# A change to a kernel

A Trainium2 kernel in Tile. Each change is traced through the code before it is run; then its result is given, and at the end why.

## The inputs

From the reference program:

~~~python
D_MODEL = 2048
BATCH = 1
SEQ = 256
DEPTH = 1
HEAD_DIM = 64
N_MIX_HEADS = D_MODEL // HEAD_DIM
A_HEADS = 3 * N_MIX_HEADS // 8
B_GROUPS = N_MIX_HEADS // 4
C_HEADS = N_MIX_HEADS - A_HEADS - B_GROUPS
A_WIDTH = A_HEADS * HEAD_DIM
B_WIDTH = B_GROUPS * HEAD_DIM
C_WIDTH = C_HEADS * HEAD_DIM
D_MIX = A_WIDTH + B_WIDTH + C_WIDTH
DILATED_PATTERNS = ((128, 1), (512, 4), (2048, 16))
BLOCK = 128
REL_BUCKETS = 32
REL_MAX_DISTANCE = 2048
CHUNK = 128
W_LORA = 64
A_LORA = 64
G_LORA = 256
C_LORA = W_LORA + A_LORA + G_LORA
C_IN_COLS = 3 * C_WIDTH + C_LORA
RWKV_GN_EPS = 64e-5
MEM_TOKENS = 256
MEM_HEADS = 4
MEM_HEAD_DIM = 128
MEM_INNER = MEM_HEADS * MEM_HEAD_DIM
D_FF = 5632
CONV_WIDTH = 3
IN_COLS = 3 * A_WIDTH + 2 * B_WIDTH + C_IN_COLS
NORM_EPS = 1e-6
NEG_INF = -1e30
DEPTH_2 = 2
HEAD_DIM_2 = 128
WINDOW = 128
RMS_EPS = 1e-6
NEG_INF_2 = -1e30
SWA_HEADS = 8
SWA_KV_HEADS = 2
SWA_WIDTH = SWA_HEADS * HEAD_DIM_2
SWA_KV_WIDTH = SWA_KV_HEADS * HEAD_DIM_2
def setup_inputs(seed=0):
    out = dict(first_inputs(seed))
    for name, value in second_inputs(seed + 1).items():
        if name != "x":
            out[name + "_2"] = value
    return out
def setup_inputs(seed=0):
    import zlib
    import numpy as np
    out = dict(_drawn_inputs(seed))
    spreads = {}
    factors = {'rwkv_a0': 3.366,
     'rwkv_k_k': 8.0,
     'rwkv_ln_bias': 8.0,
     'ffn_conv_b': 7.701,
     'norm_g_2': 8.0,
     'swa_sink_2': 8.0,
     'mla_q_norm_2': 8.0,
     'mla_w_uq_2': 3.237,
     'mla_kv_norm_2': 8.0,
     'diff_lambda_2': 2.766,
     'diff_subln_2': 8.0,
     'final_norm_2': 2.865}
    for name, (base, spread) in spreads.items():
        noise = np.random.default_rng([zlib.crc32(name.encode()), seed]).standard_normal(out[name].shape)
        drawn = base * np.exp(spread * noise) if base else spread * noise
        out[name] = jnp.asarray(drawn.astype(out[name].dtype))
    for name, factor in factors.items():
        out[name] = (out[name] * factor).astype(out[name].dtype)
    return out
~~~

## The kernel

This version passes the check below. Parts that the changes do not touch are left out, as marked.

~~~python
import math
from contextlib import ExitStack
import numpy as np
import concourse.bass as bass
import concourse.tile as tile
from concourse import mybir
F32 = mybir.dt.float32
F32R = mybir.dt.float32r
I32 = mybir.dt.int32
AF = mybir.ActivationFunctionType
ALU = mybir.AluOpType
AX = mybir.AxisListType
PSUM = bass.MemoryType.PSUM
# ... lines 14 to 83 left out
def pack(W, chunks, name):
# ... lines 85 to 92 left out
    return np.ascontiguousarray(np.concatenate(out))
GC = {}
_o = 0
for _n, _w in (("mem", 16), ("g0", 16), ("g2", 16), ("g4", 16), ("n0", 16), ("n1", 16), ("og", 16),
# ... lines 97 to 99 left out
GCW = _o
def consts():
    c = {}
    i = np.arange(128)
    ident = np.eye(128, dtype=np.float32)
    le = (i[:, None] <= i[None, :])
    lt = (i[:, None] < i[None, :])
    cumm = np.where(le, -0.5 * EM5, 0.5 * EM5).astype(np.float32)
    bi, bj = i[:, None], i[None, :]
    bm = [(bi // b == bj // b) for b in (16, 32)]
    off = [(bi // (2 * b) == bj // (2 * b)) & (bi % (2 * b) >= b) & (bj % (2 * b) < b) for b in (16, 32)]
# ... lines 111 to 117 stand in the diff
    scaled = np.log(np.maximum(d, 1) / half) / np.log(2048 / half)
    large = np.minimum(half + (scaled * (32 - half)).astype(np.int32), 31)
    bucket = np.where(d < half, d, large)
    oh = np.zeros((32, 256), np.float32)
    oh[bucket, np.arange(256)] = 1.0
    c["conehot"] = oh
    cnt = (d <= 128).astype(np.int64) + (d % 4 == 0) + (d % 16 == 0)
    lnc = np.full((12, 384), NEG, np.float32)
    lnc[:, :256] = np.where(cnt > 0, np.log(np.maximum(cnt, 1)), NEG).astype(np.float32)
    c["clnc"] = lnc
    inv = (np.float32(10000.0) ** (-np.arange(0, 64, 2, dtype=np.float32) / np.float32(64))).astype(np.float32)
    c["cinv"] = inv.reshape(1, 32)
    return c
def prep(inp):
    g = lambda k: np.asarray(inp[k])
    a = {}
    x, mem = g("x")[0], g("mem")[0]
    fm = lambda z: np.ascontiguousarray(z.reshape(256, 16, 128).transpose(2, 1, 0))
    a["xT"], a["x"], a["memT"] = fm(x), np.ascontiguousarray(x), fm(mem)
    sg, ng = g("sandwich_gains")[0], g("norm_g_2")
    qn, kn = g("mla_q_norm_2"), g("mla_kv_norm_2")
    og = np.concatenate([g("attn_out_gain")[0], g("sgu_out_gain")[0], np.ones(768, np.float32)])
    col = lambda v: v.reshape(-1, 128).T
    a["gcol"] = np.ascontiguousarray(np.concatenate(
        [col(v) for v in (g("mem_src_gain")[0], sg[0], sg[2], sg[4], ng[0], ng[1], og, qn[0], qn[1], kn[0], kn[1])], axis=1))
    a["grow"] = np.ascontiguousarray(np.stack([sg[1], sg[3], sg[5], g("final_norm_2")]))
# ... lines 144 to 160 left out
    a["mu"] = np.ascontiguousarray(np.concatenate([mu[[j - C0 for j in c]] for c in C_CHUNKS]))
    a["rrow"] = np.ascontiguousarray(np.stack([
        g("rwkv_k_k")[0], g("rwkv_k_a")[0], g("rwkv_r_k")[0].reshape(768), g("rwkv_ln_gain")[0], g("rwkv_ln_bias")[0]]))
    a["wup"] = np.ascontiguousarray(np.concatenate([g("rwkv_w_up")[0], g("rwkv_w0")[0][None]], axis=0))
    a["aup"] = np.ascontiguousarray(np.concatenate([g("rwkv_a_up")[0], g("rwkv_a0")[0][None]], axis=0))
    a["gup"] = np.ascontiguousarray(g("rwkv_g_up")[0].reshape(2, 128, 768).transpose(1, 0, 2))
    a["relb"] = np.ascontiguousarray(g("rel_bias_table"))
    a["sgw"] = np.ascontiguousarray(g("sgu_w")[0].transpose(2, 0, 1))
    a["sgb"] = np.ascontiguousarray(g("sgu_b")[0].T)
    a["sgn"] = np.ascontiguousarray(g("sgu_norm_gain"))
    cw, cb = g("ffn_conv_w")[0], g("ffn_conv_b")[0]
    a["conv"] = np.ascontiguousarray(np.stack([cw[0], cw[1], cw[2], cb]).reshape(4, 88, 128).transpose(2, 1, 0))
    a["pos"] = np.ascontiguousarray(g("positions_2").reshape(1, 256))
    a["sink"] = np.ascontiguousarray(g("swa_sink_2"))
    a["lamp"] = np.ascontiguousarray(g("diff_lambda_2").reshape(2, 256))
    a["subln"] = np.ascontiguousarray(g("diff_subln_2"))
    a.update(consts())
    return a
class Builder:
    def __init__(self, tc, A, out, dbg=None, upto=99):
        self.tc, self.nc, self.A, self.out = tc, tc.nc, A, out
        self.dbg = dbg or {}
        self.upto = upto
        self.flip = 0
        self.wn = 0
        self.pshare = 0
        self.order = None
# ... lines 188 to 193 stand in the diff
        if side:
            kw["side"] = side
        return self.tc.tile_pool(name=name, bufs=bufs, reuse_waits="tile", **kw)
    def dump(self, name, ap):
        if name in self.dbg:
            self.nc.sync.dma_start(self.dbg[name], ap)
    def mark(self, s):
        self.dbg["_m"].append((s, self.nc.next_id())) if "_m" in self.dbg else None
    def bank(self, tag=None):
# ... lines 203 to 209 stand in the diff
        return (self.smp if tag == "sm" else self.sm8).tile([128, 16], F32, tag=tag, name="rs")[:, :w]
    def copy(self, out, in_, eng=None):
        if eng is None:
            self.flip ^= 1
            eng = "a" if self.flip else "v"
        if eng == "a":
# ... lines 216 to 218 left out
    def split(self, h, l, src, eng=None):
        self.nc.scalar.copy(h, src)
        (eng or self.nc.vector).tensor_tensor(out=l, in0=src, in1=h.bitcast(F32), op=ALU.subtract)
    def rsqrt(self, y, h, al=None):
# ... lines 223 to 226 left out
        nc.vector.tensor_scalar(out=t.bitcast(I32), in0=h.bitcast(I32), scalar1=1, scalar2=None, op0=ALU.logical_shift_right)
        nc.vector.tensor_scalar(out=y.bitcast(I32), in0=t.bitcast(I32), scalar1=-1.0, scalar2=float(0x5F3759DF - 2 ** 22 - 2 ** 31), op0=ALU.mult, op1=ALU.add)
# ... lines 229 to 252 left out
    def wload(self, name, ci, gi):
        off, kn, n = woff(name, ci, gi)
        def ring(tag, dt, bufs):
            b2 = self.wbufs2[0 if tag == "wr" else 1]
            i = self.wcount[tag] = self.wcount[tag] + 1
            two = b2 and i * b2 % (bufs + b2) < b2
            return (self.wp2 if two else self.wp).tile([128, 1024], dt, tag=tag, name=tag, bufs=b2 if two else bufs)[:, :kn * n]
        r = ring("wr", F32, 3)
        self.nc.sync.dma_start(r, self.A[name][off:off + 128 * kn * n].rearrange("(p f) -> p f", p=128))
        h, l = ring("wh", F32R, 3), ring("wl", F32R, 3)
        self.wn += 1
        self.split(h, l, r, self.nc.gpsimd if self.wn % 10 < self.pshare else None)
        v = lambda z: z.rearrange("p (k n) -> p k n", k=kn)
        return v(h), v(l)
    def mm3(self, ps, xh, xl, wh, wl, first, last):
        mm = self.nc.tensor.matmul
        mm(ps, xh, wh, start=first, stop=False)
        mm(ps, xh, wl, start=False, stop=False)
        mm(ps, xl, wh, start=False, stop=last)
    def gemm(self, name, chunks, xs, evac, lag=0, pre=None):
        kt, ns, g = WSPEC[name]
        gs = gran(kt, g)
        G = len(gs)
        for ci in chunks:
            self.mark((name, ci))
            n = ns[ci]
            lg = min(lag, G) if ci == chunks[-1] else 0
            ps = [self.ps_acc.tile([128, 512], F32, tag="acc", name="acc")[:, :n] for _ in range(2)]
            order = []
            for i in range(G + lg):
                if i < G:
                    order.append((0, i))
                if i >= lg:
                    order.append((1, i - lg))
            w = {}
            for t, gi in order:
# ... lines 289 to 297 left out
                if gi == G - 1:
# ... lines 299 to 310 left out
    def gcol(self, name):
        o, w = GC[name]
        return self.gc[:, o:o + w]
    def put_T(self, hT, t, k0, src, gain=None, tag=None):
# ... lines 315 to 317 left out
        while i < n:
            g, s = (k0 + i) // 4, (k0 + i) % 4
            m = min(n - i, 4 - s)
            ps = self.bank(tag).rearrange("p (k n) -> p k n", k=4)[:, :m]
            for j in range(m):
                nc.tensor.transpose(ps[:, j], src[:, 128 * (i + j):128 * (i + j) + 128], self.ident)
            h, l = self.hT_tile(hT, t, g)
            if gain is None:
                self.split(h[:, s:s + m], l[:, s:s + m], ps)
            else:
                for j in range(m):
                    gc = gain[:, k0 + i + j:k0 + i + j + 1]
                    nc.scalar.activation(h[:, s + j], ps[:, j], AF.Copy, scale=gc)
                    nc.vector.scalar_tensor_tensor(out=l[:, s + j], in0=ps[:, j], scalar=gc, in1=h[:, s + j].bitcast(F32), op0=ALU.mult, op1=ALU.subtract)
            i += m
    def ssq(self, acc, src, j=None):
        j = self.junk(src) if j is None else j
        self.nc.scalar.activation(j, src, AF.Square, accum_out=acc)
    def junk(self, src):
        return self.tmpp.tile([128, 512], F32, tag="junk", name="junk", bufs=1)[:, :src.shape[1]]
    def col_squares(self, acc, f, pool):
        sq = pool.tile([128, 2, 256], F32, tag="sq" if acc else "sqs", name="sq", bufs=1)
        self.nc.scalar.activation(sq, f, AF.Square)
        if acc:
            self.nc.gpsimd.tensor_tensor(out=acc[0], in0=acc[0], in1=sq, op=ALU.add)
        else:
            acc.append(sq)
    def col_rstd(self, acc):
        ps = self.bank()[:, :2]
        for t in range(2):
            for k in range(2):
                self.nc.tensor.matmul(ps[:, t:t + 1], acc[0][:, k, 128 * t:128 * t + 128], self.one, start=k == 0, stop=k == 1)
        r = self.rstd(ps, D)
        return [r[:, t:t + 1] for t in range(2)]
    def resid(self, t, y, ssy, gain, hT):
        nc = self.nc
        self.mark(('resid', t))
# ... lines 355 to 363 left out
    def run(self):
        nc, tc, A = self.nc, self.tc, self.A
        with ExitStack() as st:
            self.st = st
            E = st.enter_context
            cst = E(self.pool("cst"))
            self.wp = E(self.pool("wp"))
# ... lines 371 to 377 stand in the diff
            self.drp = E(self.pool("dr", 1, DRAM))
            self.gc = cst.tile([128, GCW], F32, name="gc")
            nc.scalar.dma_start(self.gc, A["gcol"])
            one = self.one = cst.tile([128, 1], F32, name="one")
            nc.vector.memset(one, 1.0)
            nc.scalar.copy(one, one)
            self.ident = cst.tile([128, 128], F32, name="ident")
# ... lines 385 to 392 left out
def mixer(B):
    nc, tc, A = B.nc, B.tc, B.A
    mm, tr = nc.tensor.matmul, nc.tensor.transpose
    stt, tt, ts = nc.vector.scalar_tensor_tensor, nc.vector.tensor_tensor, nc.vector.tensor_scalar
    ptt = nc.gpsimd.tensor_tensor
    dr = B.drp
    o_d = dr.tile([2, 128, D], F32, name="od")
    vec_d = dr.tile([12, 384], F32, name="vecd")
    toe_d = dr.tile([12, 128 * 385], F32, name="toed")
# ... lines 402 to 407 stand in the diff
    def A_(tag, shape, bufs=1, name=None):
        return pa.tile([128] + shape, F32, tag=tag, name=name or tag, bufs=bufs)
    def B_(tag, shape, bufs=1, name=None):
        return pb.tile([128] + shape, F32, tag=tag, name=name or tag, bufs=bufs)
# ... lines 412 to 425 stand in the diff
    rs = []
    def ev_c(ci, t, ps):
        n = cns[ci]
        tag = {2: "v01", 5: "v2"}.get(ci, "rk")
        z = A_("rk", [512], 4)[:, :n] if tag == "rk" else B_(tag, [n], 2)
# ... lines 431 to 434 left out
        if t == 0:
            nc.gpsimd.memset(zs[0:1], 0.0)
            off = sum(cns[:ci])
            mub = A_("mub", [512])[:, :n]
            nc.sync.dma_start(mub, A["mu"][off:off + n].unsqueeze(0).to_broadcast([128, n]))
# ... lines 440 to 443 left out
    def mix(ci):
        B.mark(('mix', ci))
# ... lines 446 to 451 left out
    def lora(t):
        B.mark(('lora', t))
        lo = zc[0, t]
        l = A_("sa", [512], 2, "lt")[:, :384]
        nc.scalar.activation(l[:, :64], lo[:, :64], AF.Tanh)
        nc.scalar.activation(l[:, 128:384], lo[:, 128:384], AF.Sigmoid)
        nc.gpsimd.tensor_copy(l[:, 64:128], lo[:, 64:128])
        b = B.bank()
        tr(b[:64, 0:128], l[:, 0:64], B.ident)
        tr(b[:64, 128:256], l[:, 64:128], B.ident)
        tr(b[:, 256:384], l[:, 128:256], B.ident)
        tr(b[:, 384:512], l[:, 256:384], B.ident)
# ... lines 464 to 468 left out
    U = {}
    H4 = [128, 4, 64]
    def hb(ap):
        return ap.unsqueeze(2).to_broadcast(H4)
# ... lines 473 to 475 left out
    def unit_consts(g):
        c = A_("rows", [3, 256])
        nc.scalar.dma_start(c, A["rrow"][:3, 256 * g:256 * g + 256].unsqueeze(0).to_broadcast([128, 3, 256]))
        ln = B_("ln", [2, 256], 2)
        nc.scalar.dma_start(ln, A["rrow"][3:, 256 * g:256 * g + 256].unsqueeze(0).to_broadcast([128, 2, 256]))
        wa = A_("wa", [2, 256])[:65]
        nc.scalar.dma_start(wa[:, 0], A["wup"][:, 256 * g:256 * g + 256])
        nc.scalar.dma_start(wa[:, 1], A["aup"][:, 256 * g:256 * g + 256])
        wg = A_("wg", [2, 256])
        nc.scalar.dma_start(wg, A["gup"][:, :, 256 * g:256 * g + 256])
        rows[g] = (c, wa, wg, ln)
    def pre(t, g):
        B.mark(('pre', t, g))
        u = U[t, g] = {}
        c, wa, wg, _ = rows[g]
        rkz = zc[{0: 1, 1: 3, 2: 4}[g], t]
# ... lines 492 to 509 stand in the diff
        eX = A_("e", [256], 5, "eX")
        stt(out=eX, in0=sw, scalar=EM5, in1=b[:, :256], op0=ALU.mult, op1=ALU.add)
# ... lines 512 to 518 stand in the diff
        nc.vector.tensor_copy(hc, bs[:, :2])
        u["hc"] = hc
        kk = A_("kk", [256])
        tt(out=kk, in0=k, in1=c[:, 0], op=ALU.mult)
        sq = A_("sq", [256])
        nc.scalar.activation(sq, kk, AF.Square)
# ... lines 525 to 530 left out
        tt(out=h4(kk), in0=h4(kk), in1=hb(rc), op=ALU.mult)
        t1 = A_("t1", [256])
        stt(out=t1, in0=a, scalar=1.0, in1=c[:, 1], op0=ALU.subtract, op1=ALU.mult)
        stt(out=k, in0=t1, scalar=1.0, in1=k, op0=ALU.add, op1=ALU.mult)
        tt(out=a, in0=kk, in1=a, op=ALU.mult)
# ... lines 536 to 538 left out
        u["bo"] = B.sm8.tile([128, 16], F32, tag="bo", name="bo")[:, :4]
        nc.vector.tensor_reduce(out=u["bo"], in_=h4(sq), axis=AX.X, op=ALU.add)
        tt(out=eP, in0=r, in1=eP, op=ALU.mult)
        stt(out=eX, in0=kk, scalar=-1.0, in1=eX, op0=ALU.mult, op1=ALU.mult)
        be = (B_("bk", [256], 4, "be") if t == 0 else A_("e", [256], 5, "be"))
        ka = (B_("bk", [256], 4, "ka") if t == 0 else A_("e", [256], 5, "ka"))
# ... lines 545 to 551 stand in the diff
            tr(b1[:, 256 * p + 128:256 * p + 256], eP[:, s], B.ident)
            tr(b2[:, 256 * p:256 * p + 128], be[:, s], B.ident)
            tr(b2[:, 256 * p + 128:256 * p + 256], ka[:, s], B.ident)
        u["art"] = B_(f"art{t}", [2, 256], 1 + t)
        u["bkt"] = B_(f"bkt{t}", [2, 256])
# ... lines 557 to 574 stand in the diff
        for t in range(2):
            for h in range(4):
                s = gd[g][t]
                nc.sync.dma_start(X[32 * t + 8 * h:32 * t + 8 * h + 8].rearrange("p (i j) -> p i j", i=16),
                                  bass.AP(tensor=s.tensor, offset=s.offset + 128 * h, ap=[[16 * 512 + 16, 8], [512, 16], [1, 16]]))
        W = B_("MX", [512], 1)[:64]
        M = B_("M16", [64])[:64]
        def at(a, off, dims):
            return bass.AP(tensor=a.tensor, offset=a.offset + off, ap=[a.ap[0]] + dims)
# ... lines 584 to 605 left out
    def inv(g):
        B.mark(('inv', g))
        def spread(x, n, m, out):
            tt(out=out.rearrange("p h (b j) -> p h b j", j=n), in0=x.unsqueeze(2).to_broadcast([128, 4, 128 // n, n]),
               in1=m.rearrange("p (b j) -> p b j", j=n).unsqueeze(1).to_broadcast([128, 4, 128 // n, n]), op=ALU.mult)
            return out
        def comp(n):
            return B_("cT", [4, 64], 6)[:, :, :n]
        v4 = lambda b, n, o=0: b[:, 4 * n * o:4 * n * (o + 1)].rearrange("p (h j) -> p h j", h=4)
        X, T, TT = [None, None], [None, None], [None, None]
        for t in range(2):
            s = ud[g][t]
# ... lines 618 to 639 stand in the diff
                for h in range(4):
                    mm(Q[:, h], MX[:, h], TT[t][:, h], start=True, stop=True)
                T2, TT2 = comp(2 * n), comp(2 * n)
                nc.scalar.activation(T2[:, :, n:], T[t], AF.Copy, scale=lower[li])
                nc.scalar.activation(TT2[:, :, :n], TT[t], AF.Copy, scale=upper[li])
                stt(out=T2[:, :, :n], in0=T[t], scalar=upper[li], in1=P, op0=ALU.mult, op1=ALU.add)
                stt(out=TT2[:, :, n:], in0=TT[t], scalar=lower[li], in1=Q, op0=ALU.mult, op1=ALU.add)
                T[t], TT[t] = T2, TT2
                if li == 0:
# ... lines 649 to 665 stand in the diff
    def chain(t, g):
# ... lines 667 to 679 stand in the diff
        B.copy(rhs, b[:, :256])
        b = B.bank()
        for h in range(4):
            mm(b[:, 64 * h:64 * h + 64], TT[:, h], rhs[:, 64 * h:64 * h + 64], start=True, stop=True)
        sa = B_("ch", [256], 3, "sav")
        B.copy(sa, b[:, :256])
        if t == 0:
            b = B.bank()
            for h in range(4):
                p, e = h // 2, 64 * (h % 2)
                o = b[e:e + 64, 64 * p:64 * p + 64]
                s = slice(64 * h, 64 * h + 64)
                mm(o, u["be"][:, s], sa[:, s], start=True, stop=False)
                mm(o, u["ka"][:, s], v[:, s], start=False, stop=True)
            ex = B.sm(2)
            tt(out=ex, in0=U[0, g]["hc"], in1=U[1, g]["hc"], op=ALU.add)
            nc.scalar.activation(ex, ex, AF.Exp)
            S = u["S"] = B_("S", [4, 64], 2)
            nc.gpsimd.memset(S, 0.0)
            for e in range(2):
                r = slice(64 * e, 64 * e + 64)
                tt(out=S[r, e::2], in0=b[r, :128].rearrange("p (a n) -> p a n", a=2),
                   in1=ex[r].unsqueeze(2).to_broadcast([64, 2, 64]), op=ALU.mult)
        b = B.bank()
        for h in range(4):
# ... lines 705 to 712 stand in the diff
        nc.scalar.copy(y, b[:, :256])
        m = B.sm(4)
        nc.vector.tensor_reduce(out=m, in_=h4(y), axis=AX.X, op=ALU.add)
        ts(out=m, in0=m, scalar1=-1.0 / 64, scalar2=None, op0=ALU.mult)
        tt(out=h4(y), in0=h4(y), in1=hb(m), op=ALU.add)
        q = B_("yq", [256], 2)
# ... lines 719 to 722 left out
        tt(out=h4(y), in0=h4(y), in1=hb(r), op=ALU.mult)
        q = B_("yq", [256], 2)
        ptt(out=h4(q), in0=h4(v), in1=hb(u["bo"]), op=ALU.mult)
        ptt(out=q, in0=q, in1=ln[:, 1], op=ALU.add)
        tt(out=y, in0=y, in1=ln[:, 0], op=ALU.mult)
        tt(out=y, in0=y, in1=q, op=ALU.add)
        tt(out=y, in0=y, in1=u["g"], op=ALU.mult)
        nc.sync.dma_start(o_d[t, :, 1280 + 256 * g:1536 + 256 * g], y)
        if t == 1:
            B.dump(f"oc{g}", y)
    def rwkv_pre(g):
        unit_consts(g)
        for t in range(2):
# ... lines 736 to 746 stand in the diff
    asm = lambda w: B.sm8.tile([128, 16], F32, tag="asm", name="asm")[:, :w]
    def ev_a(ci, t, ps):
        if ci in (1, 4):
            nh = 8 if ci == 1 else 4
            v = C_(f"va{ci}", [nh, 65], 2)
            nc.scalar.activation(v[:, :, :64], ps.rearrange("p (h d) -> p h d", d=64), AF.Copy, scale=rs[t])
# ... lines 753 to 759 left out
        for j in range(4):
            tr(b[:, 128 * j:128 * j + 128], z[:, 128 * j:128 * j + 128], B.ident)
# ... lines 762 to 765 left out
    def attn(g):
        B.mark(('attn', g))
        for e in range(2):
            bias = C_("bias", [2, 256])
            s = toe_d[4 * g + e:4 * g + e + 1, 127:383]
            nc.scalar.dma_start(bias, bass.AP(tensor=s.tensor, offset=s.offset, ap=[[384, 128], [2 * 128 * 385, 2], [1, 256]]))
            r = slice(64 * e, 64 * e + 64)
            for t in range(2):
# ... lines 774 to 777 left out
                for i in range(2):
                    for kt in range(nk):
                        mm(b[:, i, 128 * kt:128 * kt + 128], qkT[t, g][r, i], qkT[kt, g][r, 2 + i], start=True, stop=True)
# ... lines 781 to 787 left out
                for kt in range(nk):
                    for i in range(2):
                        tr(b[:, 256 * kt + 128 * i:256 * kt + 128 * i + 128], P[:, i, 128 * kt:128 * kt + 128], B.ident)
# ... lines 791 to 793 left out
                for i in range(2):
                    for kt in range(nk):
                        mm(b[:, i], PT[:, kt, i], va[kt, g][:, 2 * i + e], start=kt == 0, stop=kt == nk - 1)
                rc = asm(2)
                nc.vector.reciprocal(out=rc.unsqueeze(2), in_=b[:, :, 64:65])
                o = C_("oa", [2, 64], 2)
                tt(out=o, in0=b[:, :, :64], in1=rc.unsqueeze(2).to_broadcast([128, 2, 64]), op=ALU.mult)
# ... lines 801 to 803 left out
                nc.sync.dma_start(bass.AP(tensor=s.tensor, offset=s.offset, ap=[[D, 128], [128, 2], [1, 64]]), o)
    u_t, g_t = {}, {}
    def sgu(t):
        B.mark(('sgu', t))
# ... lines 808 to 817 left out
        tt(out=g, in0=g, in1=sgn, op=ALU.mult)
        b = abank()
        for h in range(8):
            mm(b[:, 64 * h:64 * h + 64], wc[:, h, :], g[:, 64 * h:64 * h + 64], start=True, stop=True)
        tt(out=g.rearrange("p (h d) -> p h d", h=8), in0=b.rearrange("p (h d) -> p h d", h=8),
           in1=sgb.unsqueeze(2).to_broadcast([128, 8, 64]), op=ALU.add)
        tt(out=g, in0=g, in1=u_t[t], op=ALU.mult)
# ... lines 825 to 831 left out
    def ev_b(ci, t, ps):
        z = gp.tile([128, 512], F32, tag="su" if ci == 0 else "sg", name="sz", bufs=2)
# ... lines 834 to 840 left out
    def load_x(ci, gi):
        f = xp0.tile([128, 2, 256], F32, tag="xf", name="xf")
        k = slice(2 * gi, 2 * gi + 2)
        nc.sync.dma_start(f, A["xT"][:, k, :])
        fg = xp0.tile([128, 2, 256], F32, tag="xg", name="xg")
        tt(out=fg, in0=f, in1=g0[:, k].unsqueeze(2).to_broadcast([128, 2, 256]), op=ALU.mult)
        for t in range(2):
            h, l = B.hT_tile(hT, t, gi // 2)
            i = 2 * (gi % 2)
            B.split(h[:, i:i + 2], l[:, i:i + 2], fg[:, :, 128 * t:128 * t + 128])
        B.col_squares(xst, f, xp0)
    def ev_c0(ci, t, ps):
        if not rs:
            rs.extend(B.col_rstd(xst))
            nc.sync.dma_start(B.ident, A["ident"])
            nc.sync.dma_start(cmat, A["cmat"])
# ... lines 857 to 865 stand in the diff
    lora(1)
    B.gemm("w_c", [1], xs, ev_c)
    mix(1)
    xq.close()
    gq = ExitStack()
    gp = gq.enter_context(B.pool("sgu"))
    wc = gp.tile([128, 8, 128], F32, name="wc")
    sgb = gp.tile([128, 8], F32, name="sgb")
    sgn = gp.tile([128, 512], F32, name="sgn")
    def setup_b():
# ... lines 876 to 882 stand in the diff
        nc.scalar.dma_start(relb, A["relb"])
        nc.scalar.dma_start(oneh, A["conehot"])
        nc.scalar.dma_start(lnc, A["clnc"])
        b = abank()
        mm(b[:12, :256], relb, oneh, start=True, stop=True)
        tt(out=lnc[:, :256], in0=b[:12, :256], in1=lnc[:, :256], op=ALU.add)
        nc.sync.dma_start(vec_d, lnc)
        nc.sync.dma_start(bass.AP(tensor=toe_d.tensor, offset=toe_d.offset, ap=[[128 * 385, 12], [385, 128], [1, 384]]),
                          vec_d.unsqueeze(1).to_broadcast([12, 128, 384]))
    pc = None
    def C_(tag, shape, bufs=1, name=None):
        nonlocal pc
        if pc is None:
            gq.close()
            pc = E(B.pool("at"))
        return pc.tile([128] + shape, F32, tag=tag, name=name or tag, bufs=bufs)
    def gc(*cs):
        for c in cs:
            B.gemm("w_c", [c], xs, ev_c)
            mix(c)
    def ga(*cs):
# ... lines 904 to 916 stand in the diff
    B.xpool = B.st.enter_context(B.pool("xp", side="right"))
    B.wp2 = B.st.enter_context(B.pool("w2", side="right"))
    B.wbufs2 = B.wb2
    B.tmpp = B.st.enter_context(B.pool("tmp", 2, side="right"))
    md = ExitStack()
    p1 = md.enter_context(B.pool("md1", 1, side="right"))
    B.xr = [B.xpool.tile([128, D], F32, name=f"x{t}") for t in range(2)]
    for t in range(2):
        nc.scalar.dma_start(B.xr[t], A["x"][128 * t:128 * t + 128, :])
    kT = p1.tile([128, 4, 256], F32, name="kT")
    vM = p1.tile([128, 2, 512], F32, name="vM")
    ys = [p1.tile([128, D], F32, name=f"y{t}") for t in range(2)]
    ss = [p1.tile([128, 4], F32, name=f"ss{t}") for t in range(2)]
    oT = B.new_hT(hp2)
    ogc = B.gcol("og")
    for c in (3, 4, 0, 1, 2, 5, 6, 7):
        for t in range(2):
# ... lines 934 to 941 left out
            B.put_T(oT, t, 2 * c, ol, ogc if c < 5 else None, "sa" if c < 7 else "sd")
    def gbc(i):
        def f(ci):
            g = p1.tile([128, 512], F32, tag=f"gbc{ci % 2}", name="gbc")
            nc.scalar.dma_start(g, A["grow"][i:i + 1, 512 * ci:512 * ci + 512].to_broadcast([128, 512]))
# ... lines 947 to 963 left out
    B.gemm("w_o", [0, 1, 2, 3], B.xs(oT), post(0, B.gcol("g2"), hT2, rs2, "x1"), lag=B.lag)
    ow.close()
    p2 = md.enter_context(B.pool("md2", 2))
# ... lines 967 to 971 left out
    for g in range(4):
        nc.sync.dma_start(memf[g], A["memT"][:, 4 * g:4 * g + 4, :])
        for k in range(0, 4, 2):
            B.col_squares(mst, memf[g][:, k:k + 2], p2)
        nc.gpsimd.tensor_tensor(out=memf[g], in0=memf[g], in1=gm[:, 4 * g:4 * g + 4].unsqueeze(2).to_broadcast([128, 4, 256]), op=ALU.mult)
    rsm = B.col_rstd(mst)
    cur = {}
    def prep_m(ci, gi):
        h = m3.tile([128, 2, 256], F32R, tag="mh", name="mh")
        l = m3.tile([128, 2, 256], F32R, tag="ml", name="ml")
        B.split(h, l, memf[gi // 2][:, 2 * (gi % 2):2 * (gi % 2) + 2])
# ... lines 983 to 987 left out
    def ev_mkv(ci, t, ps):
        if ci == 0:
            z = p2.tile([128, 512], F32, tag="z", name="mkz")
            nc.scalar.activation(z, ps, AF.Copy, scale=rsm[t])
            b = B.bank()
            for h in range(4):
                tr(b[:, 128 * h:128 * h + 128], z[:, 128 * h:128 * h + 128], B.ident)
            B.copy(kT[:, :, 128 * t:128 * t + 128], q4(b))
# ... lines 996 to 999 left out
    def ev_q(ci, t, ps):
        B.mark(('cross', t))
        z = p2.tile([128, 512], F32, tag="z", name="z")
        r = B.scaled(rs2[t], 128.0 ** -0.5)
        nc.scalar.activation(z, ps, AF.Copy, scale=r)
        b = B.bank()
        for h in range(4):
            tr(b[:, 128 * h:128 * h + 128], z[:, 128 * h:128 * h + 128], B.ident)
        qT = p2.tile([128, 4, 128], F32, tag="qT", name="qT")
        B.copy(qT, q4(b))
        P = p2.tile([128, 4, 256], F32, tag="P", name="P")
        nm, den = B.sm(4), B.sm(4)
        for h2 in range(2):
            b = B.bank().rearrange("p (h n) -> p h n", h=2)
            for e in range(2):
                mm(b[:, e], qT[:, 2 * h2 + e], kT[:, 2 * h2 + e], start=True, stop=True)
# ... lines 1016 to 1024 left out
        for kt in range(2):
            b = B.bank()
            for h in range(4):
                tr(b[:, 128 * h:128 * h + 128], P[:, h, 128 * kt:128 * kt + 128], B.ident)
            pt = p2.tile([128, 4, 128], F32, tag="PT", name="PT")
            B.copy(pt, q4(b))
            PT.append(pt)
        b = q4(B.bank())
        for h in range(4):
            for kt in range(2):
                mm(b[:, h], vM[:, kt, 128 * h:128 * h + 128], PT[kt][:, h], start=kt == 0, stop=kt == 1)
        h_, l_ = B.hT_tile(hO, t, 0)
        B.split(h_, l_, b)
    B.gemm("w_q", [0], B.xs(hT2), ev_q, lag=B.lag)
    B.hT4 = B.new_hT()
    B.rs4 = [None, None]
    B.gemm("w_mo", [0, 1, 2, 3], B.xs(hO), post(1, B.gcol("g4"), B.hT4, B.rs4, "x2"), lag=B.lag)
    md.close()
def ffn(B):
    nc, tc, A = B.nc, B.tc, B.A
    mm, tr = nc.tensor.matmul, nc.tensor.transpose
    with ExitStack() as st:
        E = st.enter_context
        p1 = E(B.pool("ff1", 1))
        act = p1.tile([128, 44, 256], F32, name="act")
        cw = p1.tile([128, 88, 4], F32, name="cw")
        nc.scalar.dma_start(cw, A["conv"])
        u3 = E(B.pool("up3", 3))
        c4 = E(B.pool("up4", 4))
        ax = E(B.pool("ax", 3))
        y1 = E(B.pool("fy", 1))
        us = {}
        def ev(ci, t, ps):
# ... lines 1058 to 1065 left out
            for jp in range(2):
                b = B.bank().rearrange("p (j n) -> p j n", j=2)
                for j in range(2):
                    for tt in range(2):
                        f = 256 * jp + 128 * j
                        tr(b[:, j, 128 * tt:128 * tt + 128], us[tt][:, f:f + 128], B.ident)
# ... lines 1072 to 1089 left out
        def prep_x(ci, gi):
            h = ax.tile([128, 2, 256], F32R, tag="ah", name="ah")
            l = ax.tile([128, 2, 256], F32R, tag="al", name="al")
            B.split(h, l, act[:, 2 * gi:2 * gi + 2])
# ... lines 1094 to 1098 left out
        B.hTl = B.new_hT()
        B.rsl = [None, None]
        def ev2(ci, t, ps):
            B.ssq(ss[t][:, ci:ci + 1], ps)
            c = slice(512 * ci, 512 * ci + 512)
            if t == 0:
                gr[ci] = y1.tile([128, 512], F32, tag="gbc5", name="gbc5", bufs=2)
                nc.scalar.dma_start(gr[ci], A["grow"][2:3, c].to_broadcast([128, 512]))
# ... lines 1107 to 1112 left out
def layer_setup(B):
    nc, A = B.nc, B.A
    stt, tt, ts = nc.vector.scalar_tensor_tensor, nc.vector.tensor_tensor, nc.vector.tensor_scalar
    p0 = B.st.enter_context(B.pool("ly0", 1, side="right"))
    dst = [p0.tile([128, 256], F32, name=f"dst{t}") for t in range(2)]
    dstm = [p0.tile([128, 256], F32, name=f"dstm{t}") for t in range(2)]
    trig = [p0.tile([128, 2, 32], F32, name=f"trig{t}") for t in range(2)]
    nsink = p0.tile([128, 16], F32, name="nsink")
    sink = p0.tile([128, 16], F32, name="sink")
    lam = p0.tile([128, 2], F32, name="lam")
    subl = p0.tile([128, 2, 128], F32, name="subl")
    lam_init = [0.8 - 0.6 * math.exp(-0.3 * l) for l in range(2)]
    with ExitStack() as su:
        s1 = su.enter_context(B.pool("set1", 1))
        posk = s1.tile([128, 256], I32, name="posk")
        posq = s1.tile([128, 2], I32, name="posq")
        nc.scalar.dma_start(posk, A["pos"].to_broadcast([128, 256]))
        nc.scalar.dma_start(posq, A["pos"].rearrange("o (t p) -> p (o t)", p=128), allow_slow_non_contiguous=True)
        inv = s1.tile([128, 32], F32, name="inv")
        nc.scalar.dma_start(inv, A["cinv"].to_broadcast([128, 32]))
        nc.scalar.dma_start(sink, A["sink"].rearrange("l h -> (l h)").unsqueeze(0).to_broadcast([128, 16]))
        ts(out=nsink, in0=sink, scalar1=-1.0, scalar2=None, op0=ALU.mult)
        nc.scalar.dma_start(subl, A["subln"].unsqueeze(0).to_broadcast([128, 2, 128]))
        lp = s1.tile([128, 2, 2, 2, 64], F32, name="lp")
        nc.scalar.dma_start(lp.rearrange("p a b c d -> p (a b c d)"), A["lamp"].rearrange("l n -> (l n)").unsqueeze(0).to_broadcast([128, 512]))
        pr = s1.tile([128, 4, 64], F32, name="pr")
        tt(out=pr.rearrange("p (a b) d -> p a b d", a=2), in0=lp[:, :, :, 0], in1=lp[:, :, :, 1], op=ALU.mult)
# ... lines 1140 to 1145 left out
        nq = s1.tile([128, 2], I32, name="nq")
# ... lines 1147 to 1151 left out
        C2 = 507.0 / 2 ** 18
        C3 = rem - C2
        MAGIC = 12582912.0
        for t in range(2):
            kd = s1.tile([128, 256], I32, tag="kd", name="kd")
            tt(out=kd, in0=posk, in1=nq[:, t:t + 1].to_broadcast([128, 256]), op=ALU.add)
# ... lines 1158 to 1164 left out
            ts(out=ang, in0=inv, scalar1=posf[:, t:t + 1], scalar2=None, op0=ALU.mult)
            for i, sh in ((0, 0.25), (1, 0.0)):
# ... lines 1167 to 1172 left out
                stt(out=q, in0=k, scalar=-C2, in1=q, op0=ALU.mult, op1=ALU.add)
                stt(out=q, in0=k, scalar=-C3, in1=q, op0=ALU.mult, op1=ALU.add)
# ... lines 1175 to 1178 left out
    B.ly = (dstm, dst, trig, sink, nsink, lam, subl, lam_init)
def layers(B):
    dstm, dst, trig, sink, nsink, lam, subl, lam_init = B.ly
    with ExitStack() as st:
        E = st.enter_context
        p1 = E(B.pool("ly1", 1))
        p2 = E(B.pool("ly2", 2))
        p3 = E(B.pool("ly3", 3))
        p4 = E(B.pool("ly4", 4))
        p8 = E(B.pool("ly8", 8))
        hT, rs = B.hTl, B.rsl
        for l in range(2):
            hT, rs = layer(B, l, hT, rs, p1, p2, p3, p4, p8, dstm, dst, trig, sink, nsink, lam, subl, lam_init[l])
def layer(B, l, hT, rs, p1, p2, p3, p4, p8, dstm, dst, trig, sink, nsink, lam, subl, lam_init):
    nc, A = B.nc, B.A
    mm, tr = nc.tensor.matmul, nc.tensor.transpose
    stt, tt, ts = nc.vector.scalar_tensor_tensor, nc.vector.tensor_tensor, nc.vector.tensor_scalar
# ... lines 1196 to 1198 left out
    b2 = lambda b: b.rearrange("p (h n) -> p h n", h=2)
    tk = lambda t: slice(128 * t, 128 * t + 128)
    def transposes(src, blocks):
        b = B.bank()
        for i, j in enumerate(blocks):
            tr(b[:, 128 * i:128 * i + 128], src[:, 128 * j:128 * j + 128], B.ident)
        return b
    cqh = p1.tile([128, 3, 256], F32R, tag="cqh", name="cqh")
    cql = p1.tile([128, 3, 256], F32R, tag="cql", name="cql")
    ckh = p1.tile([128, 2, 256], F32R, tag="ckh", name="ckh")
    ckl = p1.tile([128, 2, 256], F32R, tag="ckl", name="ckl")
    rp = [p1.tile([128, 5, 64], F32, tag=f"rp{t}", name="rp") for t in range(2)]
    def lat(z, n, t, gain, H, L, f):
        B.mark(('lat', t))
# ... lines 1213 to 1219 left out
        tt(out=tmp, in0=b, in1=gain.unsqueeze(2).to_broadcast([128, nk, 128]), op=ALU.mult)
        B.split(H[:, :, tk(t)], L[:, :, tk(t)], tmp)
    def ev0(ci, t, ps):
        z = p2.tile([128, 512], F32, tag="z", name="z")
# ... lines 1224 to 1232 left out
    akT = p1.tile([128, 2, 256], F32, tag="akT", name="akT")
    aV = [p1.tile([128, 256], F32, tag=f"aV{t}", name="aV") for t in range(2)]
    def ev_akv(ci, t, ps):
        z = p2.tile([128, 512], F32, tag="z", name="z")
# ... lines 1237 to 1241 left out
    qnT = p1.tile([128, 4, 256], F32, tag="qnT", name="qnT")
    knT = p1.tile([128, 4, 256], F32, tag="knT", name="knT")
    qrT = [p1.tile([128, 2, 128], F32, tag=f"qrT{t}", name="qrT") for t in range(2)]
    krT = p1.tile([128, 256], F32, tag="krT", name="krT")
    vM = [p2.tile([128, 512], F32, tag="V", name="vM") for t in range(2)]
    wq = [B.wload(f"w_uqn{l}", 0, g) for g in range(2)]
    for h2 in range(2):
        b = b2(B.bank())
# ... lines 1250 to 1256 left out
    for t in range(2):
        b = B.bank()
# ... lines 1259 to 1262 left out
    for h2 in range(2):
        b = b2(B.bank())
# ... lines 1265 to 1270 left out
    for t in range(2):
        b = B.bank()
# ... lines 1273 to 1275 left out
    for t in range(2):
        ro = p2.tile([128, 6, 64], F32, tag="ro", name="ro")
        tm = p2.tile([128, 5, 32], F32, tag="rtm", name="rtm")
        cosb = trig[t][:, 0].unsqueeze(1).to_broadcast([128, 5, 32])
        sinb = trig[t][:, 1].unsqueeze(1).to_broadcast([128, 5, 32])
        x1, x2 = rp[t][:, :, :32], rp[t][:, :, 32:]
        tt(out=ro[:, :5, :32], in0=x1, in1=cosb, op=ALU.mult)
        tt(out=tm, in0=x2, in1=sinb, op=ALU.mult)
        tt(out=ro[:, :5, :32], in0=ro[:, :5, :32], in1=tm, op=ALU.subtract)
        tt(out=ro[:, :5, 32:], in0=x1, in1=sinb, op=ALU.mult)
        tt(out=tm, in0=x2, in1=cosb, op=ALU.mult)
        tt(out=ro[:, :5, 32:], in0=ro[:, :5, 32:], in1=tm, op=ALU.add)
# ... lines 1288 to 1291 left out
    def pv(P, t, vs):
        PT = []
        for kt in range(2):
            b = B.bank()
            for h in range(4):
                tr(b[:, tk(h)], P[:, h, tk(kt)], B.ident)
# ... lines 1298 to 1300 left out
        b = b4(B.bank())
        for h in range(4):
            for kt in range(2):
                mm(b[:, h], PT[kt][:, h], vs(kt, h), start=kt == 0, stop=kt == 1)
        return b
    osec = {}
    def mla(t):
        B.mark(('mla', t))
        P = p2.tile([128, 4, 256], F32, tag="P", name="P")
        nm, den = B.sm(4), B.sm(4)
        for e in range(2):
            b = b2(B.bank())
            r = slice(64 * e, 64 * e + 64)
            for p in range(2):
                h = 2 * p + e
                mm(b[:, p], qnT[:, h, tk(t)], knT[:, h], start=True, stop=False)
                mm(b[:, p], qrT[t][r, p], krT[r], start=False, stop=True)
# ... lines 1318 to 1325 left out
        tt(out=b4(o), in0=b, in1=rc.unsqueeze(2).to_broadcast([128, 4, 128]), op=ALU.mult)
        osec[t, 2] = o
    aqT = {}
    def ev_aq(ci, t, ps):
        z = p2.tile([128, 512], F32, tag="z", name="z")
# ... lines 1331 to 1354 left out
        tt(out=es, in0=nm, in1=sink[:, 8 * l + 4 * c:8 * l + 4 * c + 4], op=ALU.add)
        nc.scalar.activation(es, es, AF.Exp)
        tt(out=den, in0=den, in1=es, op=ALU.add)
# ... lines 1358 to 1361 left out
        tt(out=b4(o), in0=b, in1=rc.unsqueeze(2).to_broadcast([128, 4, 128]), op=ALU.mult)
# ... lines 1363 to 1388 left out
    def diff(t):
# ... lines 1390 to 1392 left out
        for h2 in range(2):
            bs = [b2(B.bank()) for _ in range(2)]
# ... lines 1395 to 1426 left out
        tt(out=b4(o), in0=b4(o), in1=r.unsqueeze(2).to_broadcast([128, 4, 128]), op=ALU.mult)
        tt(out=b4(o), in0=b4(o), in1=subl[:, l].unsqueeze(1).to_broadcast([128, 4, 128]), op=ALU.mult)
# ... lines 1429 to 1440 left out
        tt(out=o, in0=o, in1=g, op=ALU.mult)
# ... lines 1442 to 1452 left out
        tt(out=x, in0=ps, in1=x, op=ALU.add)
# ... lines 1454 to 1488 left out
~~~

## The check

Each version is built for the chip and then run in the instruction-level simulator with its race detector on. The run must end, and the outputs must be finite and agree with the reference within bounds. A version can fail by a data race, a semaphore race, a deadlock, NaN or inf, wrong values, a read of memory that it has not written, or a refusal by the build. The simulator fills memory that was never written with NaN and refuses most reads of bytes that still belong to an earlier tile. Tile gives a tile its slot at its first write; tiles of one tag take their slots in the order in which the code first writes them, while other ready work may be reordered; a deadlock over slots is found when the kernel is built. The race detector takes semaphore waits and drains, with what follows from them, as order. Queue order serves between TensorE's matmuls and transposes, except in the row-tile case below; on another engine it does not order a compute instruction's write after an earlier compute instruction's read, whatever the distance. It also counts as data races, when nothing orders them, two engines on one PSUM bank and 32-partition quadrant, reads included; two matmuls from different row tiles of one tiling mode into one bank and quadrant; and two Pool instructions in which different Q7 cores both read or both write the same 16 partitions, the cores being counted from each operand's start partition. A wait on an engine's compute instruction covers its earlier compute instructions. Most reads of SBUF or PSUM bytes last written under another tensor's name are refused, padding included.

## Change 1, to the kernel above

~~~diff
--- before.py
+++ after.py
@@ -111,7 +111,7 @@
     half = [bi % (2 * b) < b for b in (16, 32)]
     c["ident"] = ident
     c["cmat"] = np.ascontiguousarray(np.concatenate(
-        [z.astype(np.float32) for z in [cumm] + bm + off + [z.T for z in off] + [lt, le, bi % 16 == bj[:, :16]] +
+        [z.astype(np.float32) for z in [cumm] + bm + off + [z.T for z in off] + [le, lt, le, bi % 16 == bj[:, :16]] +
          half + [~z for z in half]], axis=1))
     d = 255 - np.arange(256)
     half = 16
@@ -188,6 +188,8 @@
         self.wbufs2 = (0, 0)
         self.wb2 = (0, 1)
         self.lag = 2
+        self.prio = {}
+        self.psb = {"acc": 2, "sd": 2, "sa": 2, "sp": 2}
         self.wcount = {"wr": 0, "wh": 0, "wl": 0}
     def pool(self, name, bufs=1, space=None, side=None):
         kw = {} if space is None else {"space": space}
@@ -203,7 +205,7 @@
         if tag is None:
             tag = self.pscyc[self.psn % len(self.pscyc)]
             self.psn += 1
-        return self.ps_sd.tile([128, 512], F32, tag=tag, name=tag, bufs={"sd": 3, "sa": 2}[tag])
+        return self.ps_sd.tile([128, 512], F32, tag=tag, name=tag, bufs=self.psb[tag])
     def sm(self, w=4):
         return self.smp.tile([128, 16], F32, tag="sm", name="sm")[:, :w]
     def rtile(self, tag, w):
@@ -371,7 +373,7 @@
             self.hp = E(self.pool("hp", 8))
             self.smp = E(self.pool("sm", 20))
             self.sm8 = E(self.pool("sm8", 8))
-            self.ps_acc = E(self.pool("acc", 3, PSUM))
+            self.ps_acc = E(self.pool("acc", self.psb["acc"], PSUM))
             self.ps_sd = E(self.pool("sd", 1, PSUM))
             self.pscyc = ("sd",)
             self.psn = 0
@@ -402,6 +404,7 @@
     gd = [dr.tile([2, 128, 512], F32, name=f"gd{g}") for g in range(NG)]
     ud = [dr.tile([2, 4 * 2048], F32, name=f"ud{g}") for g in range(NG)]
     abank = lambda: B.bank("sa")
+    pbank = lambda: B.bank("sp")
     rw = ExitStack()
     E = rw.enter_context
     pa, pb = E(B.pool("rwa")), E(B.pool("rwb"))
@@ -412,14 +415,14 @@
     hT = B.new_hT()
     xs = B.xs(hT)
     g0 = B.gcol("g0")
-    cmat = B_("cmat", [9 * 128 + 20])
+    cmat = B_("cmat", [10 * 128 + 20])
     cm = lambda i, n=1: cmat[:, 128 * i:128 * (i + n)]
-    msk = cm(7, 2)
-    rep16 = cmat[:, 9 * 128:9 * 128 + 16]
-    upper = [cmat[:, 9 * 128 + 16 + i:9 * 128 + 17 + i] for i in range(2)]
-    lower = [cmat[:, 9 * 128 + 18 + i:9 * 128 + 19 + i] for i in range(2)]
-    gmask = msk.bitcast(I32).unsqueeze(1).to_broadcast([128, 2, 256])
-    Gs = [B_(f"G{i}", [4, 4, 128]) for i in range(2)]
+    rep16 = cmat[:, 10 * 128:10 * 128 + 16]
+    upper = [cmat[:, 10 * 128 + 16 + i:10 * 128 + 17 + i] for i in range(2)]
+    lower = [cmat[:, 10 * 128 + 18 + i:10 * 128 + 19 + i] for i in range(2)]
+    amask, bmask = cm(8).bitcast(I32), cm(7, 3).bitcast(I32)
+    GA = [B_(f"GA{t}", [4, 128]) for t in range(2)]
+    GB = [B_(f"GB{t}", [4, 3, 128]) for t in range(2)]
     hv = B_("hv", [1])
     cns = WSPEC["w_c"][1]
     zc = {}
@@ -492,18 +495,18 @@
         r, k = rkz[:, :256], rkz[:, 256:512]
         v = zc[2, t][:, 256 * g:256 * g + 256] if g < 2 else zc[5, t]
         u["v"] = v
-        b = B.bank()
+        b = pbank()
         mm(b[:, :256], lT[t][:, 0], wa[:, 0], start=True, stop=True)
         mm(b[:, 256:], lT[t][:, 1], wa[:, 1], start=True, stop=True)
         sa = A_("sa", [512], 2)
         nc.scalar.activation(sa, b, AF.Sigmoid)
         sw, a = sa[:, :256], sa[:, 256:]
-        b = B.bank()
+        b = pbank()
         mm(b[:, :256], gT[t][:, 0], wg[:, 0], start=True, stop=False)
         mm(b[:, :256], gT[t][:, 1], wg[:, 1], start=False, stop=True)
         u["g"] = B_("gS", [256], 4)
         nc.scalar.copy(u["g"], b[:, :256])
-        b = B.bank()
+        b = pbank()
         mm(b[:, :256], cm(0), sw, start=True, stop=True)
         eP = A_("e", [256], 5, "eP")
         eN = A_("e", [256], 5, "eN")
@@ -512,7 +515,7 @@
         nc.scalar.activation(eP, b[:, :256], AF.Exp)
         nc.scalar.activation(eN, b[:, :256], AF.Exp, scale=-1.0)
         nc.scalar.activation(eX, eX, AF.Exp)
-        bs = B.bank()
+        bs = pbank()
         for p in range(2):
             mm(bs[:, p:p + 1], sw[:, 128 * p:128 * p + 128], hv, start=True, stop=True)
         hc = B.sm8.tile([128, 16], F32, tag="hc", name="hc")[:, :2]
@@ -545,7 +548,7 @@
         tt(out=be, in0=a, in1=eN, op=ALU.mult)
         tt(out=ka, in0=k, in1=eN, op=ALU.mult)
         u["be"], u["ka"] = be, ka
-        b1, b2 = B.bank(), B.bank()
+        b1, b2 = pbank(), pbank()
         for p in range(2):
             s = slice(128 * p, 128 * p + 128)
             tr(b1[:, 256 * p:256 * p + 128], eX[:, s], B.ident)
@@ -557,18 +560,25 @@
         nc.scalar.copy(u["art"], b1.rearrange("p (a n) -> p a n", a=2))
         nc.vector.tensor_copy(u["bkt"], b2.rearrange("p (a n) -> p a n", a=2))
     q4 = lambda b: b.rearrange("p (h n) -> p h n", h=4)
-    def gram(t, g):
-        B.mark(('gram', t, g))
-        u = U[t, g]
-        G = u["G"] = Gs[t]
-        art, bkt = u["art"], u["bkt"]
+    def gram_a(t, g):
+        B.mark(('gram_a', t, g))
+        art, bkt = U[t, g]["art"], U[t, g]["bkt"]
+        for e in range(2):
+            r = slice(64 * e, 64 * e + 64)
+            b = pbank()[:, :256].rearrange("p (a n) -> p a n", a=2)
+            for p in range(2):
+                mm(b[:, p], bkt[r, p, :128], art[r, p, :128], start=True, stop=True)
+            nc.vector.copy_predicated(GA[t][:, e::2], amask.unsqueeze(1).to_broadcast([128, 2, 128]), b)
+        nc.sync.dma_start(gd[g][t].rearrange("p (h n) -> p h n", h=4), GA[t])
+    def gram_b(t, g):
+        B.mark(('gram_b', t, g))
+        art, bkt = U[t, g]["art"], U[t, g]["bkt"]
         for h in range(4):
-            p, e = h // 2, 64 * (h % 2)
-            b = B.bank()
-            mm(b[:, :256], bkt[e:e + 64, p, :128], art[e:e + 64, p], start=True, stop=True)
-            mm(b[:, 256:], bkt[e:e + 64, p, 128:], art[e:e + 64, p], start=True, stop=True)
-            nc.vector.copy_predicated(G[:, h].rearrange("p (a c) n -> p a (c n)", a=2), gmask, b.rearrange("p (a n) -> p a n", a=2))
-        nc.sync.dma_start(gd[g][t].rearrange("p (h n) -> p h n", h=4), G[:, :, 0, :])
+            p, r = h // 2, slice(64 * (h % 2), 64 * (h % 2) + 64)
+            b = B.bank()[:, :384]
+            mm(b[:, :128], bkt[r, p, :128], art[r, p, 128:], start=True, stop=True)
+            mm(b[:, 128:], bkt[r, p, 128:], art[r, p], start=True, stop=True)
+            nc.vector.copy_predicated(GB[t][:, h].rearrange("p a n -> p (a n)"), bmask, b)
     def base16(g):
         B.mark(('base16', g))
         X = B_("X16", [256])[:64]
@@ -618,22 +628,21 @@
             T[t], TT[t] = comp(16), comp(16)
             nc.sync.dma_start(TT[t], bass.AP(tensor=s.tensor, offset=s.offset, ap=[[16, 128], [2048, 4], [1, 16]]))
             X[t] = spread(TT[t], 16, cm(1), B_("X", [4, 128], 2))
-            b = v4(B.bank(), 16)
+            b = v4(pbank(), 16)
             for h in range(4):
                 mm(b[:, h], X[t][:, h], rep16, start=True, stop=True)
             nc.scalar.copy(T[t], b)
         for li, n in enumerate((16, 32)):
             for t in range(2):
-                G = U[t, g]["G"]
                 Gm = B_("Gm", [4, 128], 2)
-                nc.gpsimd.tensor_tensor(out=Gm, in0=G[:, :, 0], in1=cm(5 + li).unsqueeze(1).to_broadcast([128, 4, 128]), op=ALU.mult)
-                b = v4(B.bank(), n)
+                nc.gpsimd.tensor_tensor(out=Gm, in0=GA[t], in1=cm(5 + li).unsqueeze(1).to_broadcast([128, 4, 128]), op=ALU.mult)
+                b = v4(pbank(), n)
                 for h in range(4):
                     mm(b[:, h], Gm[:, h], T[t][:, h], start=True, stop=True)
                 M = comp(n)
                 nc.scalar.copy(M, b)
                 MX = spread(b, n, cm(3 + li), q4(B_("MX", [512], 1)))
-                b = B.bank()
+                b = pbank()
                 P, Q = v4(b, n), v4(b, n, 1)
                 for h in range(4):
                     mm(P[:, h], X[t][:, h], M[:, h], start=True, stop=True)
@@ -649,17 +658,16 @@
                     X[t] = spread(TT2, 32, cm(2), B_("X", [4, 128], 2))
         lo, hi = slice(0, 64), slice(64, 128)
         for t in range(2):
-            G = U[t, g]["G"]
             F = U[t, g]["TT"] = B_("TF", [4, 128], 2)
             nc.gpsimd.tensor_copy(F[lo, :, lo], TT[t][lo])
             nc.gpsimd.tensor_copy(F[hi, :, hi], TT[t][hi])
             nc.gpsimd.memset(F[hi, :, lo], 0.0)
-            b = v4(B.bank(), 64)
+            b = v4(pbank(), 64)
             for h in range(4):
-                mm(b[:, h], G[lo, h, 0], T[t][lo, h], start=True, stop=True)
+                mm(b[:, h], GA[t][lo, h], T[t][lo, h], start=True, stop=True)
             M = comp(64)
             nc.scalar.copy(M[hi], b[hi])
-            b = v4(B.bank(), 64)
+            b = v4(pbank(), 64)
             for h in range(4):
                 mm(b[lo, h], M[hi, h], TT[t][hi, h], start=True, stop=True)
             nc.scalar.copy(F[lo, :, hi], b[lo])
@@ -667,13 +675,13 @@
         B.mark(('chain', t, g))
         u = U[t, g]
         ln = rows[g][3]
-        G, TT, v, art = u["G"], u["TT"], u["v"], u["art"]
+        G, TT, v, art = GB[t], u["TT"], u["v"], u["art"]
         S = U[0, g].get("S")
         b = B.bank()
         for h in range(4):
             p = h // 2
             o = b[:, 64 * h:64 * h + 64]
-            mm(o, G[:, h, 2], v[:, 64 * h:64 * h + 64], start=True, stop=t == 0)
+            mm(o, G[:, h, 1], v[:, 64 * h:64 * h + 64], start=True, stop=t == 0)
             if t:
                 mm(o, art[:, p, :128], S[:, h], start=False, stop=True)
         rhs = B_("ch", [256], 3, "rhs")
@@ -705,8 +713,8 @@
             p = h // 2
             o = b[:, 64 * h:64 * h + 64]
             s = slice(64 * h, 64 * h + 64)
-            mm(o, G[:, h, 1], sa[:, s], start=True, stop=False)
-            mm(o, G[:, h, 3], v[:, s], start=False, stop=t == 0)
+            mm(o, G[:, h, 0], sa[:, s], start=True, stop=False)
+            mm(o, G[:, h, 2], v[:, s], start=False, stop=t == 0)
             if t:
                 mm(o, art[:, p, 128:], S[:, h], start=False, stop=True)
         y = B_("y", [256], 2)
@@ -736,11 +744,11 @@
             pre(t, g)
     def rwkv_gram(g):
         for t in range(2):
-            gram(t, g)
+            gram_a(t, g)
         base16(g)
-    def rwkv_out(g):
-        inv(g)
+    def rwkv_chain(g):
         for t in range(2):
+            gram_b(t, g)
             chain(t, g)
     qkT, va = {}, {}
     ssa = [B.sm8.tile([128, 16], F32, tag="rs", name="ssa")[:, :6] for _ in range(2)]
@@ -857,9 +865,9 @@
         ev_c(ci, t, ps)
     B.gemm("w_c", [0], xs, ev_c0, pre=load_x)
     B.pshare = 5
-    for G in Gs:
-        nc.gpsimd.memset(G, 0.0)
-        nc.gpsimd.tensor_copy(G[:, :, 0, :], B.ident.unsqueeze(1).to_broadcast([128, 4, 128]))
+    for t in range(2):
+        nc.gpsimd.memset(GB[t], 0.0)
+        nc.gpsimd.tensor_copy(GA[t], B.ident.unsqueeze(1).to_broadcast([128, 4, 128]))
     nc.vector.memset(hv, -0.5 * EM5)
     mix(0)
     lora(0)
@@ -876,7 +884,7 @@
         nc.scalar.dma_start(wc, A["sgw"])
         nc.scalar.dma_start(sgb, A["sgb"])
         nc.scalar.dma_start(sgn, A["sgn"].to_broadcast([128, 512]))
-        tt(out=wc, in0=wc, in1=msk[:, 128:].unsqueeze(1).to_broadcast([128, 8, 128]), op=ALU.mult)
+        tt(out=wc, in0=wc, in1=cm(7).unsqueeze(1).to_broadcast([128, 8, 128]), op=ALU.mult)
         relb = gp.tile([32, 12], F32, name="relb")
         oneh = gp.tile([32, 256], F32, name="oneh")
         lnc = gp.tile([12, 384], F32, name="lnc")
@@ -904,13 +912,14 @@
         B.gemm("w_a", cs, xs, ev_a)
     def gb(*cs):
         B.gemm("w_b", cs, xs, ev_b)
-    F = dict(C=gc, A=ga, B=gb, p=rwkv_pre, g=rwkv_gram, o=rwkv_out, t=attn, s=setup_b)
-    for w in (B.order or "C2 s p0 g0 C3 p1 o0 g1 B01 C45 p2 o1 g2 A01 t0 o2 A2 t1 A34 t2").split():
-        F[w[0]](*map(int, w[1:]))
+    F = dict(C=gc, A=ga, B=gb, p=rwkv_pre, g=rwkv_gram, i=inv, c=rwkv_chain, t=attn, s=setup_b)
+    for w in (B.order or "C2 s p0 g0 C3 p1 i0 g1 c0 B01 C45 p2 i1 g2 c1 A01 t0 i2 A2 t1 c2 A34 t2").split():
+        with tc.high_priority(offset=B.prio.get(w[0], 0)):
+            F[w[0]](*map(int, w[1:]))
     B.pshare = 0
     B.mark(('end', 0))
     rw.close()
-    B.pscyc = ("sd", "sa", "sd", "sa", "sd")
+    B.pscyc = ("sd", "sa", "sp")
     ow = ExitStack()
     hp2 = ow.enter_context(B.pool("hp2", 8))
     s2 = ow.enter_context(B.pool("ol", 2))
~~~

### Trace

1. Hunks in order.
 - `cmat` constant: mask blocks `[lt, le]` become `[le, lt, le]`, so 128 more columns.
 - `__init__`: `prio = {}` and `psb`, 2 banks for each of acc, sd, sa, sp.
 - `bank`: bufs read from `psb`. `ps_acc`: bufs 3 to 2.
 - `mixer`: `pbank` (tag sp); `cmat` width 1300; `rep16`, `upper`, `lower` move by 128; `Gs` gives way to `GA[t]` [4,128] and `GB[t]` [4,3,128].
 - `pre`, `inv`: sd banks become sp banks, G block 0 becomes `GA`.
 - `gram` splits into `gram_a` (sp, writes GA and `gd`) and `gram_b` (sd, writes GB). `gram_b` is called in `rwkv_chain`.
 - `chain`: G indices 2,1,3 become 1,0,2.
 - Initialisation of GA/GB; the `wc` mask is `cm(7)`; new order string; `tc.high_priority`; later `pscyc` is sd, sa, sp.

2. Constant layout. Blocks: cumm 0, bm 1–2, off 3–4, off.T 5–6, le 7, lt 8, le 9, then 16 columns from 1280, half at 1296 and 1297, ~half at 1298 and 1299. `rep16` is 1280:1296, `upper` starts 1296, `lower` 1298, width 10*128+20 = 1300. `cm(1)`…`cm(6)` do not move. The causal mask of `wc` was `msk[:,128:]` = le; `cm(7)` is le. The layout agrees.

3. PSUM count: 2+2+2+2 = 8 banks of 2 KiB; before 3+3+2 = 8. One `gemm` chunk opens two acc tiles, which is exactly the new count. The next chunk's t=0 tile waits for the earlier evacuation. Those evacuations write tiles such as `rk` (4 slots): C0 and C1 fill four, C3 takes the two that `lora` ends, C4 the two that `pre(.,0)` ends. No evacuation waits for a later chunk's accumulator in the printed lines.

4. SBUF: `Gs` was 2*4*4*128*4 = 16384 bytes per partition. GA is 2*2048 = 4096, GB is 2*6144 = 12288, together 16384. `cmat` adds 512 bytes. Small growth, no sum needed.

5. `gram_a` arithmetic. Head h = 2p+e. For e=0, `GA[t][:, e::2]` is heads 0 and 2, with p = 0, 1 from rows 0:64; for e=1 heads 1 and 3 from rows 64:128. Data is `bkt[r,p,:128]` against `art[r,p,:128]`, the old block 0. `amask` is `cm(8)` = lt, as old block 0 used. Out, mask and data are all [128,2,128]. Unmasked places keep the identity from `tensor_copy(GA[t], B.ident...)`, written before the first `gram_a`. The DMA to `gd` sees [128,4,128] on both sides.

6. `gram_b` arithmetic. Columns 0:128 are be against the r half (old block 1, le), 128:256 ka against a (old block 2, lt), 256:384 ka against r (old block 3, le). `bmask` = `cm(7,3)` is le, lt, le. `chain` reads block 1 where it read 2, 0 where 1, 2 where 3. Masked-out places are zero from `memset(GB[t], 0.0)`. The match is exact.

7. Are different row tiles in one bank? `gram_a` takes one bank per e, and both its matmuls use the same 64 rows. `gram_b` takes one bank per head. On reuse, head 2 waits for head 0's `copy_predicated`, which waited for its matmuls. In the last part of `inv`, each bank gets only rows `lo` or only `hi`. The Trainium skill's PSUM page requires ordering between row tiles of one tiling mode in one bank and quadrant; the intervening read supplies it.

8. Lifetimes: does `gram_b` read tiles already reused? `bkt0`, `bkt1` and `art0` have one slot; `art1` has two. The order is "p0 g0 C3 p1 i0 g1 c0", so `pre(0,1)` names new `art0` and `bkt0` before `gram_b(0,0)` reads the old ones. A release depends on all accessors, so the new write waits for `gram_b(0,0)`. Stale data is excluded; the question is a cycle.

9. First wait: `pre(0,1)`. `b1` and `b2` fill both sp slots while copies into `art0` and `bkt0` wait. `gram_b(0,0)` needs old `art`, `bkt`, `bmask`, `GB[0]` and sd banks. The sd tiles earlier in code are those of `lora`, finished without `p1`. So it can run ahead as ready work, four tiles through two slots, each freed by its `copy_predicated`. The copies then proceed. Had `gram_b` used sp, this would have closed a cycle; it uses `B.bank()` with `pscyc = ("sd",)`.

10. Second wait: `pre(1,1)`. `art1` has a second slot, so `b1` is copied out and frees one sp slot. `bkt1` waits for `gram_b(1,0)`, and `b2` holds the other. `gram_b(1,0)` takes sd tiles after `chain(0,0)`, which needs `TT` from `inv(0)`, which needs sp tiles after `b2`. Does `inv(0)` run on one sp slot? The first `b` is read into T and freed; in the loop, `b` is read into `M` and `MX`, then the P/Q bank is opened and reads only SBUF copies; the last two banks go one after another through `M[hi]`. Never two live. Slots come from a free pool, so one is enough. `inv(0)` needs `ud[0]` and GA of g=0, both ready.

11. Does `chain(0,0)` need anything of group 1? It needs GB[0], TT, v, be and ka of t=0 (`bk`, 4 slots, two per group), `hc` of both t of g=0, `bo` of t=0, `ln` of g=0, ch, S, y, yq and sm. None follows `bkt1`. `u["g"]` has 4 slots: two groups of two. After it `gram_b(1,0)` runs and `bkt1` is freed. The left-out lines of `base16` could take an sd bank ahead of `gram_b`; the printed ones show only SBUF and DRAM tiles.

12. Next trip: `p2` waits on `gram_b(0,1)`, whose sd tiles follow `chain(1,0)`; that finishes from `inv(0)`. `art1` for g=2 takes the slot freed by `chain(1,0)`. `pre(1,2)` repeats step 10 with `inv(1)`; TF's two slots are free after `chain(.,0)`. For the last, `i2`, `c2` have no later `pre`. No cycle here.

13. Overwrites: `gram_a(t,1)` comes after `inv(0)` in code, and `chain` no longer reads GA. `gram_b(t,1)` writes GB[t] after `chain(t,0)`. Tile orders both. The Pool `Gm` multiply has SBUF operands only, so no illegal PSUM use.

14. Later phases: cycling sd, sa, sp with two slots each allows six consecutive live banks; `diff` opens two at once. `high_priority(offset=0)` from an empty `prio` changes order at most, not data dependence; its code is not printed.

15. Weighing: values, masks, sizes and banks agree. The riskiest new access is `gram_b`'s late read of single-slot `bkt1` across `p1`; it closes through `1 + t` slots for `art`, which leaves `inv(0)` one sp bank, and through sd for `gram_b`. The residual risk is a build deadlock if the scheduler were less free. The forecast is a pass.

Verdict before the run: it passes the check (chance of passing: 71 in 100).

### Result

The version passed the check.

## Why change 1 passed

A near version failed with a data race:

~~~text
PsumBankConflict: PSUM bank conflict (core 0): PE WRITE(sp_944) and the earlier PE WRITE(sp_944) both use PSUM bank 6, partitions 0-31, and nothing orders them: the earlier instruction is PE instruction #329 and engine PE is only synchronized with PE instructions through #322. PSUM collision: two Tensor Engine matmuls from different row tiles (stationary operands at SBUF partitions 0 and 64, tiling mode 64x128) write the same PSUM bank quadrant (partitions 0-127 and 0-127) without ordering. The PE array runs different row tiles of one tiling mode concurrently; on trn2 this is NRT error 1004 (PSUM_COLLISION) at 4 or more fp32 columns per matmul and silently wrong sums at 1-2 columns.
[cut]
~~~

From that version to this one:

~~~diff
--- before.py
+++ after.py
@@ -564,9 +564,10 @@
         B.mark(('gram_a', t, g))
         art, bkt = U[t, g]["art"], U[t, g]["bkt"]
-        b = pbank()
-        for h in range(4):
-            p, r = h // 2, slice(64 * (h % 2), 64 * (h % 2) + 64)
-            mm(b[:, 128 * h:128 * h + 128], bkt[r, p, :128], art[r, p, :128], start=True, stop=True)
-        nc.vector.copy_predicated(GA[t], amask.unsqueeze(1).to_broadcast([128, 4, 128]), q4(b))
+        for e in range(2):
+            r = slice(64 * e, 64 * e + 64)
+            b = pbank()[:, :256].rearrange("p (a n) -> p a n", a=2)
+            for p in range(2):
+                mm(b[:, p], bkt[r, p, :128], art[r, p, :128], start=True, stop=True)
+            nc.vector.copy_predicated(GA[t][:, e::2], amask.unsqueeze(1).to_broadcast([128, 2, 128]), b)
         nc.sync.dma_start(gd[g][t].rearrange("p (h n) -> p h n", h=4), GA[t])
     def gram_b(t, g):
~~~

The place most easily broken is `gram_a`. Heads with e=0 use `bkt` and `art` partitions 0:64, and heads with e=1 use 64:128, so their matmuls sit in different row tiles while both write all 128 output partitions.

The near version put all four heads in one `b = pbank()`, in head order, so the row tile changed from one matmul to the next with nothing between. Its run names that pair: stationary operands at SBUF partitions 0 and 64, mode 64x128, both writing `sp_944` in bank 6. The rule stands in the message and in the Trainium skill's PSUM page: different row tiles of one tiling mode may not write one bank and quadrant without ordering, and queue order does not serve there.

In the passing version `for e in range(2):` opens a fresh `pbank()` per e. Both matmuls of one bank read the same rows `r`, so one bank never holds two row tiles at once. When a slot of tag sp comes round again, the new tile waits for the release of the old one, whose last reader is `copy_predicated`, and that reader waited for the matmuls.

`gram_b` keeps the same rule with one `B.bank()` per head. The strided output `GA[t][:, e::2]` puts heads e and e+2 where the DMA to `gd` expects them.

On a chip. No chip run of this version is shown, and a pass in the simulator leaves that open.

The trace in hindsight. The forecast was right, and step 7 decided it: it found the row tiles and the bank per e, the very lines that differ from the failing version. One sentence of step 9 is too narrow: the sd tiles ahead of `gram_b` are not only those of `lora`, since `col_rstd`, called in `ev_c0`, takes one through `self.bank()`; it also finishes without `p1`, so the conclusion stands. Steps 8 to 12 argue that slots cannot deadlock; the pass settles that the build found no cycle, though not the exact interleaving they describe. Step 11 rested in part on left-out lines of `base16`, and step 3 on left-out evacuation lines, as their "printed lines" wording admits. Step 14's `tc.high_priority` with offset 0 was taken without its code; the pass shows only that it did no harm here.

To carry over. When matmuls of one tiling mode on partitions 0:64 and 64:128 are regrouped into PSUM tiles, check that each bank and quadrant receives one row tile only, or that a wait or an explicit drain separates the two, since TensorE queue order does not.
